# A change to a kernel

A Trainium2 kernel in raw Bass for eight cores. Each change is traced through the code before it is run; then its result is given, and at the end why.

## The inputs

From the reference program:

~~~python
D_MODEL = 1024
BATCH = 8
SEQ = 4096
DEPTH = 1
GLA_HEADS = 4
GLA_DK = 128
GLA_DV = 256
GLA_QK_W = GLA_HEADS * GLA_DK
GLA_V_W = GLA_HEADS * GLA_DV
GATE_RANK = 16
GATE_NORM = 16.0
CHUNK = 64
CONV_W = 1024
CONV_WIDTH = 3
MIX_W = GLA_V_W + CONV_W
SPLITS = [GLA_QK_W, GLA_QK_W, GLA_V_W, GLA_V_W, GATE_RANK, GATE_RANK,
          CONV_W, CONV_W, CONV_W, CONV_W]
IN_W = sum(SPLITS)
EPS = 1e-6
def setup_inputs(seed: int = 0) -> dict:
    key = jax.random.key(seed)
    ks = jax.random.split(key, 14)
    nrm = lambda k_, shp, sc: jax.random.normal(k_, shp, jnp.float32) * sc
    return {
        "x": nrm(ks[0], (BATCH, SEQ, D_MODEL), 1.0),
        "norm_g": 1.0 + nrm(ks[1], (DEPTH, D_MODEL), 0.02),
        "w_in": nrm(ks[2], (DEPTH, D_MODEL, IN_W), D_MODEL ** -0.5),
        "w_gk_f": nrm(ks[3], (DEPTH, GATE_RANK, GLA_QK_W), GATE_RANK ** -0.5),
        "b_gk_f": nrm(ks[4], (DEPTH, GLA_QK_W), 0.1),
        "w_gk_b": nrm(ks[5], (DEPTH, GATE_RANK, GLA_QK_W), GATE_RANK ** -0.5),
        "b_gk_b": nrm(ks[6], (DEPTH, GLA_QK_W), 0.1),
        "gla_norm_g": 1.0 + nrm(ks[7], (DEPTH, GLA_DV), 0.02),
        "conv_w": nrm(ks[8], (DEPTH, CONV_WIDTH, CONV_W), CONV_WIDTH ** -0.5),
        "conv_b": nrm(ks[9], (DEPTH, CONV_W), 0.02),
        "w_out": nrm(ks[10], (DEPTH, MIX_W, D_MODEL), MIX_W ** -0.5),
        "final_g": 1.0 + nrm(ks[11], (D_MODEL,), 0.02),
    }
~~~

## The kernel

This version passes the check below. Parts that the changes do not touch are left out, as marked.

~~~python
import numpy as np
from contextlib import ExitStack
import concourse.bass as bass
import concourse.mybir as mybir
from concourse.bass_utils import run_bass_kernel_spmd
F32 = mybir.dt.float32
BF16 = mybir.dt.bfloat16
I16 = mybir.dt.int16
AF = mybir.ActivationFunctionType
ALU = mybir.AluOpType
D = 1024
KC = 8
NH = 4
IN_W = 7200
EPS = 1e-6
OQ, OK_, OV, OZA, OLR, OB, OC, OH, OZC = 0, 512, 1024, 2048, 3072, 3104, 4128, 5152, 6176
QSCALE = 128.0 ** -0.5
# ... lines 18 to 24 stand in the diff
    UNITS = KC * NG
    U_END = (2 * NG, 4 * NG, 6 * NG, 8 * NG)
    nc = bass.Bass("TRN2", target_bir_lowering=False, dynamic_dma_scratch_size=8192)
    x_d = nc.dram_tensor("x", [S, D], F32, kind="ExternalInput").ap()
# ... lines 29 to 42 left out
    def unit_at(i):
        if i < 2 * NG:
            return i % 2, i // 2
        return i // NG, i % NG
# ... lines 47 to 65 left out
    fill_no = {}
    fills = [0] * 8
    def number(bank, key):
        fills[bank] += 1
        fill_no[key] = (bank, fills[bank])
    def first_part(h, n):
        lo, hi = 4 * U_END[h], 4 * U_END[h + 1]
        if n < 0:
            return lo
        return min(hi, lo + 2 + n * (hi - lo - 2) // (NT - 1))
    for t in range(NT):
        number(4 + t % 2, ("x", t))
    for g in range(NG):
        number(6, ("lr", g))
    for p in range(4 * U_END[0]):
        number(CONV_BANK[p % 4], ("conv", p))
# ... lines 82 to 89 stand in the diff
                number(1, ("gkb", r))
                number(2, ("q", r))
                number(3, ("k", r))
                number(4, ("vz_hi", r))
                number(6, ("vz_lo", r))
            if j:
# ... lines 96 to 120 stand in the diff
        def sem(name):
            return st.enter_context(nc.semaphore(name))
        ps = st.enter_context(nc.psum_tensor("ps", [128, 8, 512], F32))
        psh = ps.bitcast(BF16)
# ... lines 125 to 128 left out
        gcol, gngc, bgk = cols[:, 0:8], cols[:, 8:10], cols[:, 10:18]
# ... lines 130 to 138 left out
        T = [sb("T%d" % i, [128, 256], F32, side="right") for i in range(2)]
# ... lines 140 to 150 left out
        with ExitStack() as p4:
            yt = [None, None]
            yt[1] = sb("yt1", [128, 16, 512], BF16, p4)
            yt[0] = sb("yt0", [128, 16, 512], BF16, p4)
            wo = sb("wo", [128, 16, D], BF16, p4)
            r4 = [sb("r4_%d" % i, [128, D], F32, p4) for i in range(3)]
# ... lines 157 to 163 left out
        ystg = [sb("ystg%d" % i, [128, 2, 512], BF16) for i in range(2)]
# ... lines 165 to 182 left out
        with ExitStack() as py:
            y3 = sb("y3", [128, 2, S], BF16, py)
        wob = r4[1].bitcast(BF16)
        def wo_at(c):
            return (4, 0, 12, 8)[c // 4] + c % 4
        full_s = [sem("bank%d_filled" % b) for b in range(8)]
        free_s = [sem("bank%d_evacuated" % b) for b in range(8)]
# ... lines 190 to 197 left out
        s_ta, s_tb, s_tc, s_yc = sem("tap1_done"), sem("tap0_done"), sem("tap2_done"), sem("yc_done")
        s_ycst = [sem("yc_stored%d" % i) for i in range(2)]
        s_sp, s_cum, s_E, s_Ei, s_D = sem("sp_done"), sem("cum_done"), sem("E_done"), sem("Ei_done"), sem("Dall_done")
        s_v, s_sg, s_att = sem("v_done"), sem("sg_steps"), sem("att_f_copied")
        s_To, s_sbs, s_sf = sem("odd_bwd_state_done"), sem("sbs_done"), sem("sf_done")
# ... lines 203 to 205 left out
        s_wst, s_wos, s_fg = sem("w_out_staged"), sem("w_out_scaled"), sem("fg_loaded")
        s_wost = [sem("w_out_kept%d" % i) for i in range(2)]
        s_wol = [sem("w_out_loaded%d" % i) for i in range(4)]
        s_yt = [sem("yt_loaded%d" % i) for i in range(2)]
# ... lines 210 to 213 left out
        def full(key):
            bank, no = fill_no[key]
            return full_s[bank], no
        def free(key):
            bank, no = fill_no[key]
            return free_s[bank], no
# ... lines 220 to 229 left out
        with nc.Block() as block:
            @block.tensor
            def _(e):
                def before(key):
                    bank, no = fill_no[key]
                    if no > 1:
                        e.wait_ge(free_s[bank], no - 1)
                    return bank
                def conv_part(p):
                    i, part = divmod(p, 4)
                    c, g = unit_at(i)
                    b = before(("conv", p))
                    if g == 0:
                        e.wait_ge(s_wc[c % 2][part], 16 * (c // 2 + 1))
                    if c == 0 and part == 0:
                        e.wait_ge(*free(("x", 4 * g + 2)))
                        e.wait_ge(*free(("x", 4 * g + 3)))
                    for k in range(KC):
                        ins = e.matmul(ps[:, b, :], lhsT=wc[c % 2][:, part, k, :], rhs=hT[:, g, k, :],
                                       start=(k == 0), stop=(k == KC - 1))
                    ins.then_inc(full_s[b], 1)
                def lowrank(g):
# ... lines 252 to 256 left out
                    for k in range(KC):
                        ins = e.matmul(ps[0:32, b, :], lhsT=wlr[:, k, :], rhs=hT[:, g, k, :], start=(k == 0), stop=(k == KC - 1))
                    ins.then_inc(full_s[b], 1)
                e.wait_ge(s_cst, 2)
                for t in range(NT):
# ... lines 262 to 269 left out
                    for c in range(KC):
                        ins = e.transpose(psh[:, b, c * 128:(c + 1) * 128], xn[t % 4][:, c * 128:(c + 1) * 128], ident[:])
                    ins.then_inc(full_s[b], 1)
                    if t >= 4:
                        conv_part(2 * (t - 4) + 1)
# ... lines 275 to 280 stand in the diff
                        tok = slice(group_of(r) * 512, (group_of(r) + 1) * 512)
                        if r == 0:
                            e.wait_ge(s_wg, 32)
                            e.wait_ge(*free(("lr", NG - 1)))
                        b = before(("gkf", r))
                        e.matmul(ps[:, b, :], lhsT=wg[:, 0, hc], rhs=lrT[:, tok], start=True, stop=True).then_inc(full_s[b], 1)
                        b = before(("gkb", r))
                        e.matmul(ps[:, b, :], lhsT=wg[:, 1, hc], rhs=lrT[:, tok], start=True, stop=True).then_inc(full_s[b], 1)
                    def q_proj(r):
# ... lines 290 to 292 left out
                        for k in range(KC):
                            ins = e.matmul(ps[:, b, :], lhsT=whd[:, k, 0:128], rhs=hT[:, group_of(r), k, :], start=(k == 0), stop=(k == KC - 1))
                        ins.then_inc(full_s[b], 1)
                    def k_proj(r):
                        b = before(("k", r))
                        for k in range(KC):
                            ins = e.matmul(ps[:, b, :], lhsT=whd[:, k, 128:256], rhs=hT[:, group_of(r), k, :], start=(k == 0), stop=(k == KC - 1))
# ... lines 300 to 311 stand in the diff
                                               rhs=whd[:, k, 256:768], start=(k == 0), stop=(k == KC - 1))
                        ins.then_inc(full_s[b], 1)
                    def key_transposes(r):
                        b = before(("T", r))
                        e.wait_ge(*free(("k", r)))
                        for j in range(4):
                            e.transpose(psh[:, b, j * 128:(j + 1) * 128], kb[:, j * 128:(j + 1) * 128], ident[:])
                        for j in range(4):
                            ins = e.transpose(psh[:, b, 512 + j * 128:512 + (j + 1) * 128], kf[:, j * 128:(j + 1) * 128], ident[:])
                        ins.then_inc(full_s[b], 1)
                    def scores(which, r):
                        b = before((which, r))
                        e.wait_ge(*free(("q", r)))
                        for j in range(2):
                            tt = (2 if which == "A1" else 0) + j
# ... lines 327 to 329 left out
                            ins = e.matmul(ps[:, b, 256 + j * 128:256 + (j + 1) * 128], lhsT=kb[:, tt * 128:(tt + 1) * 128],
                                           rhs=qb[:, n * 128:(n + 1) * 128], start=True, stop=True)
                        ins.then_inc(full_s[b], 1)
                    def bwd_products(which, r):
                        b = before((which, r))
                        n0 = 4 * group_of(r) + (3 if which == "S_hi" else 1)
                        e.wait_ge(*free(("T", r)))
                        e.wait_ge(s_v, 2 * r + (1 if which == "S_hi" else 2))
                        for j in range(2):
                            n = n0 - j
                            if n:
                                ins = e.matmul(ps[:, b, j * 256:(j + 1) * 256], lhsT=ktokb[:, n % 4, :], rhs=v[:, n, :],
                                               start=True, stop=True)
                        ins.then_inc(full_s[b], 1)
                    def y_transposes(m):
                        b = before(("Y", m))
                        for j2 in range(2):
                            e.wait_ge(*free(("O", 2 * m + j2)))
                        for j2 in range(2):
                            for j in range(2):
                                ins = e.transpose(psh[:, b, j * 256 + j2 * 128:j * 256 + (j2 + 1) * 128],
                                                  ytok[(2 * m + j2) % 4][:, j * 128:(j + 1) * 128], ident[:])
                        ins.then_inc(full_s[b], 1)
# ... lines 353 to 360 stand in the diff
                    vz_proj("vz_hi", r0)
                    vz_proj("vz_lo", r0)
                    for r in range(r0 + 1, r0 + NG):
                        gates(r)
                        vz_proj("vz_hi", r)
# ... lines 366 to 371 left out
                        bwd_products("S_lo", r - 1)
                        vz_proj("vz_lo", r)
                    r = r0 + NG - 1
                    key_transposes(r)
# ... lines 376 to 389 stand in the diff
                        i = h * NT + n
                        ch = slice(n * 128, (n + 1) * 128)
                        b = before(("O", i))
                        if n == 0:
                            e.wait_ge(*free(("vz_hi", h * NG + NG - 1)))
                            e.wait_ge(*free(("A1", h * NG + NG - 1)))
                            e.wait_ge(s_sbs, (NT - 1) * (h + 1))
                        e.matmul(ps[:, b, 0:256], lhsT=attm[:, n, :], rhs=v[:, n, :], start=True, stop=False)
                        if n:
# ... lines 399 to 401 left out
                            e.matmul(ps[:, b, 0:256], lhsT=qf[:, ch], rhs=sf[n % 4][:], start=False, stop=True).then_inc(full_s[b], 1)
                        else:
                            e.matmul(ps[:, b, 0:256], lhsT=qb[:, ch], rhs=sbs[:, n, :], start=False, stop=True).then_inc(full_s[b], 1)
                    def slot(n):
                        if n < NT - 1:
                            fwd_product(n)
# ... lines 408 to 461 stand in the diff
            def _(e):
                def rms_rstd(i, src, n_elems, junk_ap):
                    ss, lnv, rstd = stat_cols(i)
                    e.activation(out=junk_ap, in_=src, func=AF.Square, accum_out=ss).then_inc(s_ss, 1)
                    e.wait_ge(s_ss, i + 1)
                    e.activation(out=lnv, in_=ss, func=AF.Ln, bias=EPS, scale=1.0 / n_elems).then_inc(s_ln, 1)
                    e.wait_ge(s_ln, i + 1)
                    e.activation(out=rstd, in_=lnv, func=AF.Exp, scale=-0.5).then_inc(s_rstd, 1)
                def conv_part(p):
                    i, part = divmod(p, 4)
# ... lines 472 to 520 left out
                def decays(r):
                    h = r // NG
                    e.wait_ge(s_cum, 2 * (r + 1))
                    if r:
                        e.wait_ge(*free(("q", r - 1)))
                        e.wait_ge(s_D, 2 * r)
                    if r % NG == 0:
                        e.wait_ge(s_yc, U_END[h])
                    e.activation(out=E[:], in_=cum[:], func=AF.Exp, scale=-1.0 / 16).then_inc(s_E, 1)
# ... lines 530 to 547 stand in the diff
                    e.activation(out=attm[:, n:n + 2, :], in_=ps[:, 1, 0:256].rearrange("p (j t) -> p j t", j=2), func=AF.Copy).then_inc(s_att, 1)
# ... lines 549 to 561 stand in the diff
                        score_copy("A0", r - 1)
# ... lines 563 to 571 stand in the diff
                    if h < NH - 1:
                        e.wait_ge(*free(("k", r)))
                        e.wait_ge(s_D, 2 * (r + 1))
                        for n in range(NT):
                            if n:
                                out_rstd(h * NT + n - 1)
# ... lines 578 to 589 stand in the diff
                    ss, lnv, rstd = tile_cols(t)
                    e.activation(out=junk_r[:], in_=r4[t % 3][:], func=AF.Square, accum_out=ss).then_inc(s_tss, 1)
                    e.wait_ge(s_tss, t + 1)
                    e.activation(out=lnv, in_=ss, func=AF.Ln, bias=EPS, scale=1.0 / D).then_inc(s_tln, 1)
# ... lines 594 to 605 stand in the diff
                            out_rstd(hb + n)
                        n += 1
# ... lines 608 to 614 stand in the diff
                    if part:
                        e.wait_ge(*full(("conv", p)))
                    if part == 1:
                        e.wait_ge(*free(("conv", p - 1)))
                        if i >= 3:
                            e.wait_ge(s_tc, sum_no[i - 3] + 1)
                        e.tensor_tensor(out=u[i % 3][:, 1:513], in0=ps[:, b, :], in1=hcs[i % 2][:], op=ALU.mult).then_inc(free_s[b], 1)
                    elif part == 2:
                        e.wait_ge(s_sgz, 3 * i + 3)
                        e.tensor_tensor(out=s[:], in0=ps[:, b, :], in1=s[:], op=ALU.mult).then_inc(free_s[b], 1)
                    elif part == 3:
# ... lines 626 to 632 stand in the diff
                    e.wait_ge(s_ta, no + 1)
                    e.wait_ge(s_halo, halo_no[i])
                    e.scalar_tensor_tensor(out=t[:], in0=w[:, 0:512], scalar=cw[:, c:c + 1], in1=t[:],
                                           op0=ALU.mult, op1=ALU.add).then_inc(s_tb, 1)
                    e.wait_ge(s_tb, no + 1)
                    e.scalar_tensor_tensor(out=t[:], in0=w[:, 2:514], scalar=cw[:, 16 + c:17 + c], in1=t[:],
                                           op0=ALU.mult, op1=ALU.add).then_inc(s_tc, 1)
# ... lines 640 to 699 left out
                def z_gate(which, r):
                    g = group_of(r)
                    b, j = (4, 2) if which == "vz_hi" else (6, 0)
                    i = 2 * r + (0 if which == "vz_hi" else 1)
                    e.wait_ge(s_sg, 3 * i + 3)
                    if which == "vz_hi" and g < NG - 2:
                        e.wait_ge(s_t2st[g % 2], 16 * (3 * (r // NG) + (NG - 1 - g) // 2))
                    e.tensor_tensor(out=t2r[g % 2][:, j:j + 2, :], in0=ps[:, b:b + 2, 256:512], in1=sg[i % 2][:], op=ALU.mult).then_inc(free_s[b], 1)
                def bwd_states(which, r):
                    h, g = r // NG, group_of(r)
# ... lines 710 to 722 stand in the diff
                            e.tensor_copy(out=T[n % 2][:], in_=src).then_inc(last, 1)
# ... lines 724 to 726 left out
                        if j:
                            e.wait_ge(s_To, odd_states(h, n + 1))
                        else:
                            e.wait_ge(*free(("S_hi", r) if which == "S_lo" else ("S_lo", r - 1)))
                        e.scalar_tensor_tensor(out=T[n % 2][:], in0=T[(n + 1) % 2][:], scalar=Dall[:, 1, n + 1:n + 2],
                                               in1=src, op0=ALU.mult, op1=ALU.add).then_inc(last, 1)
                def y_evac(m):
                    h, m1 = divmod(m, 16)
# ... lines 735 to 759 stand in the diff
                    e.wait_ge(s_rstd, NT + i + 1)
                    if n % 4 == 0 and g >= 2:
                        e.wait_ge(s_t2ld[g % 2], 16 * (3 * h + g // 2))
                    if i >= 4:
# ... lines 764 to 781 stand in the diff
                        score_merge("A0", r - 1)
                        z_gate("vz_lo", r - 1)
                        bwd_states("S_hi", r - 1)
                        q_decays(r)
                        k_decays(r)
                        bwd_states("S_lo", r - 1)
                        z_gate("vz_hi", r)
                        score_merge("A1", r - 1)
# ... lines 790 to 818 stand in the diff
                        e.wait_ge(s_x4[t % 3], 16 * (t // 3 + 1))
# ... lines 820 to 826 stand in the diff
                    if t == 0:
                        e.wait_ge(s_fg, 16)
# ... lines 829 to 853 stand in the diff
                        n += 1
                final(NT - 1)
            @block.gpsimd
            def _(e):
# ... lines 858 to 879 left out
                for part in range(4):
                    load_wc(1, part)
                e.wait_ge(s_cst, 6)
                e.memset(rm[:, 0:512:128], 0.0).then_inc(s_cst, 1)
                for j in range(2):
                    e.affine_select(out=pmask[:, j, :], in_=pmask[:, j, :], compare_op=ALU.is_gt, fill=0.0, base=0,
# ... lines 886 to 892 stand in the diff
                        e.wait_ge(*free(("conv", p)))
# ... lines 894 to 902 left out
                        for j in summed_with(i):
                            no = sum_no[j]
                            if no >= 2:
                                e.wait_ge(s_yc, no - 1)
                            e.tensor_scalar(out=t1[no % 2][:], in0=u[j % 3][:, 1:513], scalar1=cw[:, 8 + c:9 + c],
# ... lines 908 to 914 stand in the diff
                    if no >= 2:
                        e.wait_ge(s_ycst[no % 2], 16 * (no // 2))
                    e.tensor_tensor(out=yc[no % 2][:], in0=t1[no % 2][:], in1=sgz[i % 3][:], op=ALU.mult).then_inc(s_yc, 1)
                e.wait_ge(s_ld, 16)
                for p in range(4 * U_END[0]):
# ... lines 920 to 929 left out
                def bwd_casts(which, r):
                    g = group_of(r)
                    n0 = 4 * g + (3 if which == "S_hi" else 1)
                    e.wait_ge(s_D, 2 * (r + 1))
                    for n in (n0, n0 - 1):
                        if n == 0:
                            continue
                        if n % 2 and n > 1:
                            e.wait_ge(s_To, odd_states(r // NG, n))
                        else:
                            e.wait_ge(*free((which, r)))
                        e.tensor_scalar(out=sbs[:, n - 1, :], in0=T[n % 2][:], scalar1=Dall[:, 1, n:n + 1], scalar2=None,
                                        op0=ALU.mult).then_inc(s_sbs, 1)
                def fwd_cast(h, n):
                    i = h * NT + n
                    e.wait_ge(*free(("S", i)))
                    if n >= 3:
                        e.wait_ge(*full(("O", i - 3)))
                    e.tensor_scalar(out=sf[(n + 1) % 4][:], in0=T[n % 2][:], scalar1=Dall[:, 0, n:n + 1], scalar2=None,
                                    op0=ALU.mult).then_inc(s_sf, 1)
                def load_wo(j):
# ... lines 951 to 958 stand in the diff
                        decay_ends(r)
# ... lines 960 to 963 left out
                        bwd_casts("S_hi", r - 1)
# ... lines 965 to 990 stand in the diff
                            fwd_cast(NH - 1, n)
                        if half == 0:
# ... lines 993 to 999 left out
            def _(e):
# ... lines 1001 to 1014 left out
                def store_after(p):
                    i, part = divmod(p, 4)
# ... lines 1017 to 1031 left out
                def load_t2(h, g):
                    for j2 in range(2):
                        e.wait_ge(*free(("O", h * NT + 4 * (g - 2) + 2 + j2)))
                    e.wait_ge(s_t2st[g % 2], 48 * (h + 1))
                    e.dma_start(out=t2r[g % 2][:].rearrange("p t v -> p (t v)"), in_=t2_d[h, g]).then_inc(s_t2ld[g % 2], 16)
# ... lines 1037 to 1048 left out
                def keep_w_out(c):
                    e.wait_ge(s_wos, c + 1)
                    e.dma_start(out=wos_d[:, c, :], in_=wob[:, (c % 2) * D:(c % 2 + 1) * D]).then_inc(s_wost[c % 2], 16)
# ... lines 1052 to 1068 left out
                def load_x4(t):
                    if t >= 3:
                        for half in range(2):
                            e.wait_ge(*free(("out", 2 * (t - 3) + half)))
                    e.dma_start(out=x4[t % 3][:], in_=x_d[t * 128:(t + 1) * 128, :]).then_inc(s_x4[t % 3], 16)
                for h in range(NH):
                    r0 = h * NG
                    if h:
# ... lines 1077 to 1082 stand in the diff
                        for n in range(NT):
                            if n % 4 == 0 and 4 <= n < NT - 4:
                                load_t2(h, n // 4 + 1)
                            for p in range(first_part(h, n - 1), first_part(h, n)):
# ... lines 1087 to 1097 left out
                        for p in range(first_part(h, NT - 1), first_part(h, NT)):
                            store_after(p)
                load_yt(0)
                e.dma_start(out=fg[:], in_=final_g_d.partition_broadcast(128)).then_inc(s_fg, 16)
# ... lines 1102 to 1111 stand in the diff
                            load_t2(NH - 1, n // 4 + 1)
                        n += 1
# ... lines 1114 to 1119 left out
def kernel(x, norm_g, w_in, w_gk_f, b_gk_f, w_gk_b, b_gk_b, gla_norm_g, conv_w, conv_b, w_out, final_g):
    x = np.asarray(x, dtype=np.float32)
    B, S, _ = x.shape
    if S not in _NC_CACHE:
# ... lines 1124 to 1146 left out
~~~

## The check

Each version is built for the chip and then run in the instruction-level simulator with its race detector on. The run must end, and the outputs must be finite and agree with the reference within bounds. A version can fail by a data race, a semaphore race, a deadlock, NaN or inf, wrong values, a read of memory that it has not written, or a refusal by the build. The simulator fills memory that was never written with NaN and refuses most reads of bytes that still belong to an earlier tile.

## Change 1, to the kernel above

~~~diff
--- before.py
+++ after.py
@@ -18,7 +18,7 @@
 CONV_OFF = (OH, OC, OZC, OB)
 NCOL = 50
 CONV_BANK = (2, 3, 0, 1)
-SCALE_AT = (18, 19, 21, 22, 24, 25, 27, 28)
+SCALE_AT = (17, 19, 21, 23, 25, 27, 29)
 def build(S=4096):
     NT = S // 128
     NG = S // 512
@@ -82,8 +82,7 @@
     for h in range(NH):
         for j in range(NG + 1):
             if j == 0 and h:
-                number(6, ("Y", h * 16 - 2))
-                number(6, ("Y", h * 16 - 1))
+                number(5, ("Y", h * 16 - 1))
             if j < NG:
                 r = h * NG + j
                 number(0, ("gkf", r))
@@ -96,25 +95,25 @@
                 r = h * NG + j - 1
                 number(0, ("T", r))
                 number(1, ("A0", r))
-                if j == NG and h < NH - 1:
-                    for p in range(first_part(h, -1), first_part(h, 0)):
-                        number(CONV_BANK[p % 4], ("conv", p))
                 number(0, ("S_hi", r))
                 number(1, ("A1", r))
-                number(0, ("S_lo", r))
+                number(0 if j < NG else 4, ("S_lo", r))
+        if h < NH - 1:
+            for p in range(first_part(h, -1), first_part(h, 0)):
+                number(CONV_BANK[p % 4], ("conv", p))
         for n in range(NT):
             if n < NT - 1:
-                number(7, ("S", h * NT + n))
+                number(6 + n % 2, ("S", h * NT + n))
             if h < NH - 1:
                 for p in range(first_part(h, n), first_part(h, n + 1)):
                     number(CONV_BANK[p % 4], ("conv", p))
             number(4 + n % 2, ("O", h * NT + n))
-            if n % 2 and n >= 3 and (n < NT - 1 or h == NH - 1):
-                number(6, ("Y", h * 16 + (n - 3) // 2))
-    number(6, ("Y", NH * 16 - 1))
+            if n % 2 == 0 and n >= 2:
+                number(5, ("Y", h * 16 + (n - 2) // 2))
+    number(5, ("Y", NH * 16 - 1))
     for t in range(NT):
         for half in range(2):
-            number(2 * (t % 2) + half, ("out", 2 * t + half))
+            number(2 * ((t + 1) % 2) + half, ("out", 2 * t + half))
     with ExitStack() as st:
         def sb(name, shape, dt, stack=st, side=None):
             return stack.enter_context(nc.sbuf_tensor(name, shape, dt, side=side))
@@ -275,6 +274,33 @@
                 lowrank(NG - 1)
                 for p in range(2 * (NT - 4), 2 * NT):
                     conv_part(p)
+                EARLY = list(range(8, 16)) + list(range(6))
+                EARLY_AT = {0: (18, 26), 1: (26, 34), 2: (34, 42), 3: (42, 49), 4: (49, 56), 5: (56, 63)}
+                def out_mm(t, half, cs):
+                    g, tt = t // 4, t % 4
+                    key = ("out", 2 * t + half)
+                    b = fill_no[key][0]
+                    for c in cs:
+                        if c == 8:
+                            before(key)
+                            if tt == 0 and half == 0:
+                                e.wait_ge(s_yt[g % 2], 64 * (g // 2 + 1))
+                        if t == 0 and half == 0 and c % 4 == 0:
+                            e.wait_ge(s_wol[c // 4], 16)
+                        if c in (6, 7):
+                            lhsT = y3[:, c - 6, t * 128:(t + 1) * 128]
+                        else:
+                            lhsT = yt[g % 2][:, c, tt * 128:(tt + 1) * 128]
+                        ins = e.matmul(ps[:, b, :], lhsT=lhsT, rhs=wo[:, wo_at(c), half * 512:(half + 1) * 512],
+                                       start=(c == 8), stop=(c == 7))
+                    if cs[-1] == 7:
+                        ins.then_inc(full_s[b], 1)
+                def out_early(lo, hi):
+                    for i in range(lo, hi):
+                        out_mm(i // 28, i // 14 % 2, [EARLY[i % 14]])
+                def out_late(t, half):
+                    e.wait_ge(*free(("Y", 16 * (NH - 1) + t // 2)))
+                    out_mm(t, half, [6, 7])
                 for h in range(NH):
                     hc = slice(h * 128, (h + 1) * 128)
                     def gates(r):
@@ -300,12 +326,12 @@
                         ins.then_inc(full_s[b], 1)
                     def vz_proj(which, r):
                         b = before((which, r))
-                        if r % NG == 0:
-                            if which == "vz_hi":
-                                e.wait_ge(*free(("O", h * NT - 1) if h else ("x", NT - 1)))
-                            elif h:
-                                e.wait_ge(*free(("S", h * NT - 2)))
                         for j in range(2):
+                            if r % NG == 0 and j:
+                                if which == "vz_hi":
+                                    e.wait_ge(*free(("Y", 16 * h - 1) if h else ("x", NT - 1)))
+                                elif h:
+                                    e.wait_ge(*free(("S", h * NT - 3)))
                             tt = (2 if which == "vz_hi" else 0) + j
                             for k in range(KC):
                                 ins = e.matmul(ps[:, b + j, :], lhsT=hT[:, group_of(r), k, tt * 128:(tt + 1) * 128],
@@ -353,8 +379,6 @@
                     r0 = h * NG
                     q_proj(r0)
                     gates(r0)
-                    if h:
-                        y_transposes(16 * h - 2)
                     k_proj(r0)
                     if h:
                         y_transposes(16 * h - 1)
@@ -376,14 +400,18 @@
                     scores("A0", r)
                     if h < NH - 1:
                         conv_part(4 * U_END[h])
+                    else:
+                        out_early(0, 9)
                     bwd_products("S_hi", r)
                     scores("A1", r)
+                    bwd_products("S_lo", r)
                     if h < NH - 1:
                         conv_part(4 * U_END[h] + 1)
-                    bwd_products("S_lo", r)
+                    else:
+                        out_early(9, 18)
                     def fwd_product(n):
                         b = before(("S", h * NT + n))
-                        if n == 0:
+                        if n < 2:
                             e.wait_ge(*free(("vz_lo", h * NG + NG - 1)))
                         e.matmul(ps[:, b, 0:256], lhsT=ktokf[:, n, :], rhs=v[:, n, :], start=True, stop=True).then_inc(full_s[b], 1)
                     def chunk_out(n):
@@ -408,54 +436,30 @@
                         if h < NH - 1:
                             for p in range(first_part(h, n), first_part(h, n + 1)):
                                 conv_part(p)
+                        else:
+                            out_early(*EARLY_AT.get(n, (0, 0)))
                         chunk_out(n)
-                        if n % 2 and n >= 3 and (n < NT - 1 or h == NH - 1):
-                            y_transposes(16 * h + (n - 3) // 2)
+                        if n % 2 == 0 and n >= 2:
+                            y_transposes(16 * h + (n - 2) // 2)
                     if h < NH - 1:
                         for n in range(NT):
                             slot(n)
-                def out_mm(t, half, cs):
-                    g, tt = t // 4, t % 4
-                    key = ("out", 2 * t + half)
-                    if cs[0] == 8:
-                        before(key)
-                    if cs[0] == 8 and tt == 0 and half == 0:
-                        e.wait_ge(s_yt[g % 2], 64 * (g // 2 + 1))
-                    b = fill_no[key][0]
-                    for c in cs:
-                        if t == 0 and half == 0 and c % 4 == 0:
-                            e.wait_ge(s_wol[c // 4], 16)
-                        if c in (6, 7):
-                            lhsT = y3[:, c - 6, t * 128:(t + 1) * 128]
-                        else:
-                            lhsT = yt[g % 2][:, c, tt * 128:(tt + 1) * 128]
-                        ins = e.matmul(ps[:, b, :], lhsT=lhsT, rhs=wo[:, wo_at(c), half * 512:(half + 1) * 512],
-                                       start=(c == 8), stop=(c == 7))
-                    if cs[-1] == 7:
-                        ins.then_inc(full_s[b], 1)
-                EARLY = list(range(8, 16)) + list(range(6))
-                LATE = [6, 7]
-                def out_late(t, half):
-                    e.wait_ge(*free(("Y", 16 * (NH - 1) + t // 2)))
-                    out_mm(t, half, LATE)
-                slot(0)
-                for n in range(1, 5):
-                    out_mm((n - 1) // 2, (n - 1) % 2, EARLY)
+                for n in range(4):
                     slot(n)
                 out_late(0, 0)
                 out_late(0, 1)
-                slot(5)
+                slot(4)
                 out_late(1, 0)
                 out_late(1, 1)
-                slot(6)
-                n = 7
+                slot(5)
+                n = 6
                 for t in range(2, NT):
                     for half in range(2):
-                        out_mm(t, half, EARLY)
+                        out_mm(t, half, EARLY[7:] if t == 2 and half == 0 else EARLY)
                         out_late(t, half)
                         if n < NT:
                             slot(n)
-                        elif n == NT:
+                        elif n == NT + 1:
                             y_transposes(16 * NH - 1)
                         n += 1
             @block.scalar
@@ -530,18 +534,25 @@
                     if r:
                         e.wait_ge(*free(("k", r - 1)))
                     e.activation(out=Ei[:], in_=cum[:], func=AF.Exp, scale=1.0 / 16).then_inc(s_Ei, 1)
-                def vz_evac(which, r):
+                def v_evac(which, r):
                     b, g = (4 if which == "vz_hi" else 6), group_of(r)
                     t0 = 4 * g + (2 if which == "vz_hi" else 0)
+                    e.wait_ge(*full((which, r)))
+                    e.activation(out=v[:, t0:t0 + 2, :], in_=ps[:, b:b + 2, 0:256], func=AF.Copy).then_inc(s_v, 1)
+                def z_sigmoid(which, r):
+                    b = 4 if which == "vz_hi" else 6
                     i = 2 * r + (0 if which == "vz_hi" else 1)
                     s = sg[i % 2]
-                    e.wait_ge(*full((which, r)))
-                    e.activation(out=v[:, t0:t0 + 2, :], in_=ps[:, b:b + 2, 0:256], func=AF.Copy).then_inc(s_v, 1)
+                    if r % NG == 0:
+                        e.wait_ge(s_yc, U_END[r // NG])
                     e.activation(out=s[:], in_=ps[:, b:b + 2, 256:512], func=AF.Exp, scale=-1.0).then_inc(s_sg, 1)
                     e.wait_ge(s_sg, 3 * i + 1)
                     e.activation(out=s[:], in_=s[:], func=AF.Ln, bias=1.0, scale=1.0).then_inc(s_sg, 1)
                     e.wait_ge(s_sg, 3 * i + 2)
                     e.activation(out=s[:], in_=s[:], func=AF.Exp, scale=-1.0).then_inc(s_sg, 1)
+                def vz_evac(which, r):
+                    v_evac(which, r)
+                    z_sigmoid(which, r)
                 def score_copy(which, r):
                     n = 4 * group_of(r) + (2 if which == "A1" else 0)
                     e.wait_ge(*full((which, r)))
@@ -549,13 +560,23 @@
                 def out_rstd(i):
                     e.wait_ge(*full(("O", i)))
                     rms_rstd(NT + i, ps[:, 4 + i % 2, 0:256], 256, junk_o[:])
+                def scale_w_out(c):
+                    e.wait_ge(s_wst, 16 * (c + 1))
+                    if c >= 2:
+                        e.wait_ge(s_wost[c % 2], 16 * (c // 2))
+                    e.activation(out=wob[:, (c % 2) * D:(c % 2 + 1) * D], in_=r4[0][:], func=AF.Copy,
+                                 scale=gngc[:, c % 2:c % 2 + 1]).then_inc(s_wos, 1)
                 for h in range(NH):
                     r0 = h * NG
                     if h:
                         out_rstd(h * NT - 1)
                     gate_sp(r0)
-                    decays(r0)
-                    vz_evac("vz_hi", r0)
+                    if h == 0:
+                        vz_evac("vz_hi", r0)
+                        decays(r0)
+                    else:
+                        decays(r0)
+                        vz_evac("vz_hi", r0)
                     for r in range(r0 + 1, r0 + NG):
                         gate_sp(r)
                         vz_evac("vz_lo", r - 1)
@@ -563,9 +584,12 @@
                         decays(r)
                         vz_evac("vz_hi", r)
                         score_copy("A1", r - 1)
+                        if r == (NH - 1) * NG + 1:
+                            scale_w_out(7)
                     r = r0 + NG - 1
-                    vz_evac("vz_lo", r)
+                    v_evac("vz_lo", r)
                     score_copy("A0", r)
+                    z_sigmoid("vz_lo", r)
                     if h < NH - 1:
                         conv_part(4 * U_END[h])
                     score_copy("A1", r)
@@ -578,12 +602,7 @@
                             for p in range(first_part(h, n), first_part(h, n + 1)):
                                 conv_part(p)
                             if h == NH - 2 and n in SCALE_AT:
-                                c = SCALE_AT.index(n)
-                                e.wait_ge(s_wst, 16 * (c + 1))
-                                if c >= 2:
-                                    e.wait_ge(s_wost[c % 2], 16 * (c // 2))
-                                e.activation(out=wob[:, (c % 2) * D:(c % 2 + 1) * D], in_=r4[0][:], func=AF.Copy,
-                                             scale=gngc[:, c % 2:c % 2 + 1]).then_inc(s_wos, 1)
+                                scale_w_out(SCALE_AT.index(n))
                 def tile_rstd(t):
                     for half in range(2):
                         e.wait_ge(*free(("out", 2 * t + half)))
@@ -594,12 +613,12 @@
                     e.wait_ge(s_tln, t + 1)
                     e.activation(out=rstd, in_=lnv, func=AF.Exp, scale=-0.5).then_inc(s_trstd, 1)
                 hb = (NH - 1) * NT
-                for n in range(5):
+                for n in range(4):
                     out_rstd(hb + n)
                 tile_rstd(0)
-                out_rstd(hb + 5)
+                out_rstd(hb + 4)
                 tile_rstd(1)
-                n = 6
+                n = 5
                 for t in range(2, NT):
                     for half in range(2):
                         if n < NT:
@@ -608,7 +627,7 @@
                     tile_rstd(t)
             @block.vector
             def _(e):
-                def conv_part(p):
+                def conv_part(p, put_off=False):
                     i, part = divmod(p, 4)
                     b = CONV_BANK[part]
                     s = sgz[i % 3]
@@ -626,7 +645,8 @@
                         e.wait_ge(*free(("conv", p - 1)))
                         e.tensor_tensor(out=s[:], in0=ps[:, b, :], in1=s[:], op=ALU.mult).then_inc(free_s[b], 1)
                         for j in summed_with(i):
-                            conv_taps(j)
+                            if j < i or not put_off:
+                                conv_taps(j)
                 def conv_taps(i):
                     c, no = unit_at(i)[0], sum_no[i]
                     w, t = u[i % 3], t1[no % 2]
@@ -710,13 +730,14 @@
                     n0 = 4 * g + (3 if which == "S_hi" else 1)
                     e.wait_ge(*full((which, r)))
                     e.wait_ge(s_D, 2 * (r + 1))
+                    b = fill_no[(which, r)][0]
                     for j in range(2):
                         n = n0 - j
                         if n == 0:
                             continue
                         done = h * (NT - 1) + (NT - 1 - n)
-                        src = ps[:, 0, j * 256:(j + 1) * 256]
-                        last = (s_To, free_s[0])[j if n > 1 else 1]
+                        src = ps[:, b, j * 256:(j + 1) * 256]
+                        last = (s_To, free_s[b])[j if n > 1 else 1]
                         if n == NT - 1:
                             if h:
                                 e.wait_ge(s_sf, h * (NT - 1))
@@ -735,25 +756,25 @@
                     g = m1 // 2
                     i = h * NG + g
                     e.wait_ge(*full(("Y", m)))
-                    src = psh[:, 6, 0:512].rearrange("p (j t) -> p j t", j=2)
+                    src = psh[:, 5, 0:512].rearrange("p (j t) -> p j t", j=2)
                     if h == NH - 1:
-                        e.tensor_copy(out=y3[:, :, m1 * 256:(m1 + 1) * 256], in_=src).then_inc(free_s[6], 1)
+                        e.tensor_copy(out=y3[:, :, m1 * 256:(m1 + 1) * 256], in_=src).then_inc(free_s[5], 1)
                     else:
                         if m1 % 2 == 0 and i >= 2:
                             e.wait_ge(s_yst[i % 2], 16 * (i // 2))
-                        e.tensor_copy(out=ystg[i % 2][:, :, (m1 % 2) * 256:(m1 % 2 + 1) * 256], in_=src).then_inc(free_s[6], 1)
+                        e.tensor_copy(out=ystg[i % 2][:, :, (m1 % 2) * 256:(m1 % 2 + 1) * 256], in_=src).then_inc(free_s[5], 1)
                 def fwd_state(h, n):
                     i = h * NT + n
                     e.wait_ge(*full(("S", i)))
                     if n == 0:
                         e.wait_ge(s_sbs, (NT - 1) * (h + 1))
-                        e.tensor_copy(out=T[0][:], in_=ps[:, 7, 0:256]).then_inc(free_s[7], 1)
+                        e.tensor_copy(out=T[0][:], in_=ps[:, 6, 0:256]).then_inc(free_s[6], 1)
                         return
                     if n >= 2:
                         e.wait_ge(s_sf, h * (NT - 1) + n - 1)
                     e.wait_ge(*free(("S", i - 1)))
                     e.scalar_tensor_tensor(out=T[n % 2][:], in0=T[(n + 1) % 2][:], scalar=Dall[:, 0, n - 1:n],
-                                           in1=ps[:, 7, 0:256], op0=ALU.mult, op1=ALU.add).then_inc(free_s[7], 1)
+                                           in1=ps[:, 6 + n % 2, 0:256], op0=ALU.mult, op1=ALU.add).then_inc(free_s[6 + n % 2], 1)
                 def y_gate(i):
                     h, n = divmod(i, NT)
                     g = n // 4
@@ -764,18 +785,25 @@
                         e.wait_ge(*full(("Y", (i - 4) // 2)))
                     e.scalar_tensor_tensor(out=ytok[i % 4][:], in0=ps[:, 4 + i % 2, 0:256], scalar=stat_cols(NT + i)[2],
                                            in1=t2r[g % 2][:, n % 4, :], op0=ALU.mult, op1=ALU.mult).then_inc(free_s[4 + i % 2], 1)
+                def put_off_taps(h, n):
+                    for p in range(first_part(h, n), first_part(h, n + 1)):
+                        i, part = divmod(p, 4)
+                        if part == 3 and unit_at(i)[1] == NG - 1:
+                            conv_taps(i)
                 e.wait_ge(s_cst, 9)
                 for h in range(NH):
                     r0 = h * NG
                     if h:
                         y_gate(h * NT - 1)
-                        y_evac(16 * h - 2)
+                        put_off_taps(h - 1, NT - 1)
+                        y_evac(16 * h - 1)
                     scans(r0)
-                    if h:
-                        y_evac(16 * h - 1)
+                    if h == 0:
+                        z_gate("vz_hi", r0)
                     q_decays(r0)
                     k_decays(r0)
-                    z_gate("vz_hi", r0)
+                    if h:
+                        z_gate("vz_hi", r0)
                     for r in range(r0 + 1, r0 + NG):
                         scans(r)
                         key_copies(r - 1)
@@ -790,29 +818,30 @@
                     r = r0 + NG - 1
                     key_copies(r)
                     score_merge("A0", r)
+                    bwd_states("S_hi", r)
                     z_gate("vz_lo", r)
-                    bwd_states("S_hi", r)
                     score_merge("A1", r)
+                    bwd_states("S_lo", r)
                     if h < NH - 1:
                         conv_part(4 * U_END[h] + 1)
-                    bwd_states("S_lo", r)
                     if h < NH - 1:
                         for n in range(NT):
                             if n < NT - 1:
                                 fwd_state(h, n)
-                            if n % 2 == 0 and n >= 4:
-                                y_evac(16 * h + (n - 4) // 2)
+                            if n % 2 and n >= 3:
+                                y_evac(16 * h + (n - 3) // 2)
                             if n:
                                 y_gate(h * NT + n - 1)
+                                put_off_taps(h, n - 1)
                             for p in range(first_part(h, n), first_part(h, n + 1)):
-                                conv_part(p)
+                                conv_part(p, put_off=True)
                 def slot(n):
                     if n < NT - 1:
                         fwd_state(NH - 1, n)
+                    if n % 2 and n >= 3:
+                        y_evac(16 * (NH - 1) + (n - 3) // 2)
                     if n:
                         y_gate((NH - 1) * NT + n - 1)
-                    if n % 2 == 0 and n >= 4:
-                        y_evac(16 * (NH - 1) + (n - 4) // 2)
                 def resid(t, half):
                     hs = slice(half * 512, (half + 1) * 512)
                     if half == 0:
@@ -820,7 +849,7 @@
                         if t >= 3:
                             e.wait_ge(s_out[t % 3], 16 * (t // 3))
                     e.wait_ge(*full(("out", 2 * t + half)))
-                    b = 2 * (t % 2) + half
+                    b = 2 * ((t + 1) % 2) + half
                     e.tensor_tensor(out=r4[t % 3][:, hs], in0=ps[:, b, :], in1=x4[t % 3][:, hs], op=ALU.add).then_inc(free_s[b], 1)
                 def final(t):
                     e.wait_ge(s_trstd, t + 1)
@@ -829,25 +858,25 @@
                     r = r4[t % 3]
                     e.scalar_tensor_tensor(out=r[:], in0=r[:], scalar=tile_cols(t)[2], in1=fg[:],
                                            op0=ALU.mult, op1=ALU.mult).then_inc(s_fin, 1)
-                for n in range(5):
+                for n in range(4):
                     slot(n)
                 e.wait_ge(s_wos, 8)
                 for i in range(2):
                     e.wait_ge(s_wost[i], 64)
                 resid(0, 0)
                 resid(0, 1)
-                slot(5)
+                slot(4)
                 resid(1, 0)
                 resid(1, 1)
                 final(0)
-                slot(6)
-                n = 7
+                slot(5)
+                n = 6
                 for t in range(2, NT):
                     for half in range(2):
                         resid(t, half)
                         if n <= NT:
                             slot(n)
-                        elif n == NT + 1:
+                        elif n == NT + 2:
                             y_evac(16 * NH - 1)
                         if half == 0:
                             final(t - 1)
@@ -886,7 +915,7 @@
                                     pattern=[[-1, 128]], channel_multiplier=1).then_inc(s_cst, 1)
                 e.dma_start(out=wg[0:16, 0, :], in_=w_gk_f_d).then_inc(s_wg, 16)
                 e.dma_start(out=wg[16:32, 1, :], in_=w_gk_b_d).then_inc(s_wg, 16)
-                def conv_part(p):
+                def conv_part(p, put_off=False):
                     i, part = divmod(p, 4)
                     c, g = unit_at(i)
                     if part == 1:
@@ -908,7 +937,8 @@
                                             scalar2=cb[:, c:c + 1], op0=ALU.mult, op1=ALU.add).then_inc(s_ta, 1)
                     elif part == 3:
                         for j in summed_with(i):
-                            conv_end(j)
+                            if j < i or not put_off:
+                                conv_end(j)
                 def conv_end(i):
                     no = sum_no[i]
                     e.wait_ge(s_tc, no + 1)
@@ -951,8 +981,15 @@
                     e.wait_ge(*full(("vz_lo", (NH - 1) * NG + j)))
                     c = 8 + 4 * j
                     e.dma_start(out=wo[:, wo_at(c):wo_at(c) + 4, :], in_=w_out_v[:, c:c + 4, :]).then_inc(s_wol[2 + j], 16)
+                def put_off_ends(h, n):
+                    for p in range(first_part(h, n), first_part(h, n + 1)):
+                        i, part = divmod(p, 4)
+                        if part == 3 and unit_at(i)[1] == NG - 1:
+                            conv_end(i)
                 for h in range(NH):
                     r0 = h * NG
+                    if h:
+                        put_off_ends(h - 1, NT - 1)
                     decay_ends(r0)
                     for r in range(r0 + 1, r0 + NG):
                         j = r - r0
@@ -965,26 +1002,28 @@
                         bwd_casts("S_lo", r - 1)
                     r = r0 + NG - 1
                     bwd_casts("S_hi", r)
+                    bwd_casts("S_lo", r)
                     if h < NH - 1:
                         conv_part(4 * U_END[h] + 1)
-                    bwd_casts("S_lo", r)
                     if h < NH - 1:
                         for n in range(NT):
                             if n < NT - 1:
                                 fwd_cast(h, n)
                             if n < KC:
                                 load_whd(h + 1, n)
+                            if n:
+                                put_off_ends(h, n - 1)
                             for p in range(first_part(h, n), first_part(h, n + 1)):
-                                conv_part(p)
+                                conv_part(p, put_off=True)
                                 c = p // (4 * NG)
                                 if p % (4 * NG) in (6, 10, 14, 18) and 4 <= c + 1 < KC:
                                     load_wc(c + 1, p % (4 * NG) // 4 - 1)
                 def store_out(t):
                     e.wait_ge(s_fin, t + 1)
                     e.dma_start(out=out_d[t * 128:(t + 1) * 128, :], in_=r4[t % 3][:]).then_inc(s_out[t % 3], 16)
-                for n in range(7):
+                for n in range(6):
                     fwd_cast(NH - 1, n)
-                n = 7
+                n = 6
                 for t in range(2, NT):
                     for half in range(2):
                         if n < NT - 1:
@@ -1077,6 +1116,8 @@
                         store_y(16 * h - 1)
                     for r in range(r0, r0 + NG - 2):
                         store_t2(r)
+                        if h == NH - 1 and r == r0 + 1:
+                            keep_w_out(7)
                         if h == NH - 1 and r - r0 in (3, 4):
                             load_wo(r - r0 - 3)
                     if h < NH - 1:
@@ -1102,10 +1143,8 @@
                 load_yt(1)
                 for t in range(3):
                     load_x4(t)
-                for n in range(4, 7):
-                    if n % 4 == 0:
-                        load_t2(NH - 1, n // 4 + 1)
-                n = 7
+                load_t2(NH - 1, 2)
+                n = 6
                 for t in range(2, NT):
                     for half in range(2):
                         if n % 4 == 0 and n < NT - 4:
~~~

### Trace

1. Hunks, in order.
- `SCALE_AT` drops to seven entries.
- Numbering: Y moves from bank 6 to 5, S to banks 6/7, the last `S_lo` of a head to bank 4, the conv pair after it, and `out` pairs swap (tile 0 in 2/3, tile 1 in 0/1).
- PE: `out_mm` and `out_late` are moved up, with a new `out_early`. The `vz_proj` waits move to j=1. Y transposes run at even n.
- Scalar: `vz_evac` is split, `scale_w_out(7)` is added, and the head-0 order changes.
- Vector and GpSimd: `put_off` taps and ends, bank indices, reordered `bwd_states`.
- Tail: slots shift by one; sync gains `keep_w_out(7)`.

2. Bank 5 holds x, odd O, Y, and the upper half of `vz_hi`, which is numbered only in bank 4. Does `vz_hi` overwrite a live O or Y? The bank 4 predecessor at a head's start is O(n=30). Bank 5 ends with O(31), then Y(16h-1), and j=1 waits `free(("Y", 16 * h - 1) if h else ("x", NT - 1))`. Tile 31 is in bank 4+1=5. Within a head, `z_gate` frees bank 4 after reading `b:b+2`. Then O(1) follows O(0) on PE, and O(0) waits on the last `vz_hi`. Both banks are covered.

3. Fill order in bank 5: PE slot 2 does O(2), then Y0. `before` needs O(1) free, from `y_gate(1)` in vector slot 2. O(3) needs Y0 evacuated, in vector slot 3 (`n % 2 and n >= 3`, m=0). That slot first needs `fwd_product(3)`, which PE issues before `chunk_out(3)`, so there is no cycle. At n=30 PE makes m=14, and vector evacuates it at n=31. m=15 is made after `k_proj` of the next head, following `y_gate(h*NT-1)`. The numbering puts Y15 there as well. Counts agree.

4. Banks 6/7: `vz_lo` is numbered in 6 only. In head 0 the bank 6 predecessor is the last low-rank fill, and 7 is untouched. In a later head, `before` waits S(30) in bank 6 and j=1 waits `("S", h * NT - 3)`, which is n=29, the last odd S, in bank 7. S(0) and S(1) both take `if n < 2` on the last `vz_lo`. `fwd_state` reads `6 + n % 2` and increments the same bank. No bank 7 access is left open.

5. The last `S_lo` in bank 4: its predecessor is `vz_hi` of the same round, freed by `z_gate`. `bwd_states` takes `b = fill_no[(which, r)][0]`, so source and increment follow. There n=1, j=0 gives `last = free_s[4]`, and n=0 is skipped: exactly one increment. O(0) then waits for it. `bwd_casts` uses `free((which, r))`, also bank 4. PE order is S_hi, A1, S_lo, conv lo+1; vector is S_hi, z_gate, A1, S_lo, conv lo+1; GpSimd is S_hi, S_lo, conv lo+1. These are compatible.

6. Scalar split. `sg[i % 2]` reuse: the next `vz_hi` or `vz_lo` fill needs the preceding `z_gate` to have freed its bank, so `sg` has been read. `s_v` still counts hi then lo. In a head's last round score copy A0 no longer waits behind the sigmoid, and vector merges A0 before `z_gate`. In head 0 `z_sigmoid` precedes `decays`; can its `s_yc >= U_END[0]` = 16 hang? The opening loops over `4 * U_END[0]` parts call `conv_part(p)` with `put_off` false, so those 16 ends are issued earlier. Vector's head-0 order runs `z_gate` before `q_decays`, matching scalar. No cycle.

7. Put-off taps. With NT=32, `first_part(h, n)` = lo+2+2n, so part lo+31 is in slot 14 and lo+63 in slot 30. They are put off to slots 15 and 31; slot 31's own range is hi..hi, empty. Could `u` be overwritten first? Unit i+3 waits `s_tc >= sum_no[i - 3] + 1`. GpSimd's `conv_end(i)` waits `s_tc` from vector slot 15; vector needs `s_ta`, issued by GpSimd in slot 13. Reuse of `t1[no % 2]` still waits `s_yc >= no - 1`. The body of `summed_with` is left out; its `j < i` split against `part == 3 and unit_at(i)[1] == NG - 1` fits a row's last unit being summed with itself. Every put-off unit is finished inside its head, so `s_yc` reaches 32 before head 1's `decays`.

8. `scale_w_out(7)`: indices 0..6 run at n=17..29 of head 2, and c=7 in round 25. It waits `s_wst` 128 and `s_wost[1]` 48; sync's `keep_w_out(7)` comes after `store_t2(25)`, before the `load_wo` calls at rounds 27 and 28. The staging lines are left out. Vector still waits `s_wos` 8 and both `s_wost` at 64, four per half, before `resid` overwrites `r4`.

9. Early output products. `out_early(0, 9)` starts tile 0 half 0 in bank 2, whose previous fill is the last q, freed by `q_decays`. Half 1 in bank 3 follows the last k. Tile 1 uses banks 0/1 from i=28 (slot 1) and 42 (slot 3), after S_hi and A1 are freed. The ranges 0-9, 9-18, 18-26, 26-34, 34-42, 42-49, 49-56, 56-63 have no gap. Tile 1 half 1 ends at 55, in slot 4, before `out_late(1, 1)`; tile 2 half 0 has seven, and `EARLY[7:]` supplies the rest. Interleaved groups lie in different banks, and the start flag clears only its own bank, as the Trainium skill's PSUM page states, so no partial sum is lost.

10. Is the early read of `yt` or `wo` premature or stuck? `c == 8` waits `s_yt[0]` 64, and each fourth c waits its `s_wol`. The body of `load_yt` is left out, so its own waits cannot be checked; what is printed before it in sync's head 3 goes only to `store_t2` of round r0+5. GpSimd's `load_wo` waits on `full` of earlier `vz_lo` rounds, already past on PE. y3 chunks 6 and 7 wait for Y.

11. Tail by order. PE: slots 0-3, late 0, slot 4, late 1, slot 5, then tile 2 half 0, slot 6. Vector: slots 0-3, resid 0, slot 4, resid 1, final 0, slot 5, resid(2,0), slot 6. Tile 2 early in PE slot 5 needs resid(0,0), already done. `out_late(0)` needs Y48: PE slot 2, vector slot 3. Tile 2 needs Y49: PE slot 4, vector slot 5. Scalar rstds 0-3 precede tile 0; rstd 4 then serves `y_gate(4)` in slot 5. At the end vector's slot(32) runs `y_gate(31)`, PE's n=33 transposes Y63, vector's n=34 evacuates it, and tile 30 reads it much later.

12. Sync's `load_t2(3, 2)` waits O(2), O(3), freed by slot 4, and feeds `y_gate(8)` in slot 9. GpSimd casts 0-5, then 6 with tile 2, matching vector. `resid` reads `2 * ((t + 1) % 2) + half`, as numbered.

13. No printed line leaves a fault. The riskiest new access is the early product before `S_hi`, closed by `e.wait_ge(s_yt[g % 2], ...)`; the unseen `load_yt` waits and w_out staging are the remaining risk, a hang first. The forecast is a pass.

Verdict before the run: it passes the check (chance of passing: 80 in 100).

### Result

The version passed the check.

## Why change 1 passed

A near version failed with a data race:

~~~text
RaceCondition: Single-core race (core 0)
WRITE(sg0) without proper synchronization with prior op READ(t1_0) which is Pool instruction #95, but this WRITE is only synchronized with Pool instructions through #88.
Prior Instruction I-14977 :  PL TensorTensor out=[dt.bfloat16@yc0_set:[[512, 128], [1, 512]]] in=[dt.float32@t1_0_set:[[512, 128], [1, 512]], dt.float32@sgz1_set:[[512, 128], [1, 512]]] op=AluOpType.mult  update:S[yc_done]++1
Current Instruction I-8621 : ACT Activation out=[dt.float32@sg0_set:[[512, 128], [1, 512]]] in=[dt.float32@ps_set+2304:[[4096, 128], [512, 2], [1, 256]], 0, -1, 0] func=ActivationFunctionType.Exp  update:S[sg_steps]++1
~~~

From that version to this one:

~~~diff
--- before.py
+++ after.py
@@ -544,4 +544,6 @@
                     i = 2 * r + (0 if which == "vz_hi" else 1)
                     s = sg[i % 2]
+                    if r % NG == 0:
+                        e.wait_ge(s_yc, U_END[r // NG])
                     e.activation(out=s[:], in_=ps[:, b:b + 2, 256:512], func=AF.Exp, scale=-1.0).then_inc(s_sg, 1)
                     e.wait_ge(s_sg, 3 * i + 1)
@@ -848,5 +850,5 @@
                             e.wait_ge(s_out[t % 3], 16 * (t // 3))
                     e.wait_ge(*full(("out", 2 * t + half)))
-                    b = 2 * (t % 2) + half
+                    b = 2 * ((t + 1) % 2) + half
                     e.tensor_tensor(out=r4[t % 3][:, hs], in0=ps[:, b, :], in1=x4[t % 3][:, hs], op=ALU.add).then_inc(free_s[b], 1)
                 def final(t):
~~~

The easiest place to break is head 0. Its order is now `vz_evac("vz_hi", r0)` before `decays(r0)`, while later heads keep `decays(r0)` first. `decays` holds `e.wait_ge(s_yc, U_END[h])`. That wait used to stand ahead of the sigmoid on the scalar queue, so the swap drops it there.

What keeps it right is the same wait inside `z_sigmoid`: `if r % NG == 0: e.wait_ge(s_yc, U_END[r // NG])`. For head 0 this is 16, the 16 sums of the opening parts. `v_evac` goes ahead without it.

The near version lacked that wait. Its message names a scalar Exp writing `sg0` against the Pool product that reads `t1_0` and raises `yc_done`. The two names share bytes; the allocations are left out, so the overlay rests on the message. The offset 2304 is 4·512 + 256, the upper half of bank 4, hence a `vz_hi` fill. It is round 0: the added wait acts only at a head's first round, and in later heads `decays`, which holds the same wait, already comes first. The scalar engine was ordered with Pool only through #88, not #95. The rule, taken from the message, is that the write must be ordered after the read.

The other differing line, `b = 2 * ((t + 1) % 2) + half`, makes `resid` read and free the banks that `number(2 * ((t + 1) % 2) + half, ...)` assigns. The near version's mismatch there was not reported: the race came first.

The trace in hindsight. The forecast was right. Step 6 reached the deciding line, `s_yc >= U_END[0]` = 16, but tested it only for a hang; that it orders the `sg` write after the Pool read of `t1` was not seen, and step 13 named the early products as the riskiest access instead. Step 12 did check the other repaired line, `resid`'s bank. Step 7 rested on a guess about `summed_with`, step 8 on left-out staging and step 10 on the unseen `load_yt`. The pass settles those doubts for the simulator: no hang and no race there. It settles nothing about a chip.

To carry over. When a swap moves an engine's instruction ahead of a block that begins with a wait, list what that wait guarded for the moved instruction too, shared bytes under another buffer name included, and look for the same wait at its new place.
